# A change to a kernel

A Trainium2 kernel in raw Bass. Each change is traced through the code before it is run; then its result is given, and at the end why.

## The inputs

From the reference program:

~~~python
D_MODEL = 1024
BATCH = 1
SEQ = 256
DEPTH = 2
GRID_W = 64
CTX_LEN = 256
POS_BASE = 10000.0
LN_EPS = 1e-6
SSM_HEADS = 24
SSM_HEAD_DIM = 64
D_INNER = SSM_HEADS * SSM_HEAD_DIM
SSM_GROUPS = 4
HEADS_PER_GROUP = SSM_HEADS // SSM_GROUPS
SSM_STATE = 128
CONV_W = 5
CONV_CH = D_INNER + 2 * SSM_GROUPS * SSM_STATE
CHUNK = 128
FOURIER_GROUPS = 4
FOURIER_GROUP_DIM = 256
FOURIER_W = FOURIER_GROUPS * FOURIER_GROUP_DIM
N_BRANCH = 2
OFF_XBC = D_INNER
OFF_DT = OFF_XBC + CONV_CH
OFF_FOUR = OFF_DT + 2 * SSM_HEADS
OFF_GATE = OFF_FOUR + FOURIER_W
N_IN = OFF_GATE + N_BRANCH * D_MODEL
N_EXPERTS = 64
TOP_K = 8
N_EXPERT_GROUPS = 8
TOPK_GROUPS = 4
EXPERT_FF = 256
SHARED_FF = 256
ROUTE_SCALE = 2.5
MOE_BLOCK = 128
DEEPNORM_ALPHA = (2 * DEPTH) ** 0.25
DEEPNORM_BETA = (8 * DEPTH) ** -0.25
kernel_name = 'hybrid_ssd_fourier_moe_diffusion_block'
~~~

The reference program's inputs, by name, type and shape:

~~~text
x: float32 [1, 256, 1024]
c: float32 [1, 1024]
ctx: float32 [1, 256, 1024]
c_ctx: float32 [1024]
w_ada: float32 [2, 1024, 6144]
b_ada: float32 [2, 6144]
w_in: float32 [2, 1024, 7216]
conv_w: float32 [2, 5, 2560]
conv_b: float32 [2, 2560]
dt_bias: float32 [2, 2, 24]
a_log: float32 [2, 2, 24]
d_skip: float32 [2, 24]
ssm_norm_w: float32 [2, 1536]
w_br_ssm: float32 [2, 1536, 1024]
w_br_four: float32 [2, 1024, 1024]
w_out: float32 [2, 1024, 1024]
ln1_g: float32 [2, 1024]
ln1_b: float32 [2, 1024]
ln2_g: float32 [2, 1024]
ln2_b: float32 [2, 1024]
router_w: float32 [2, 1024, 64]
router_bias: float32 [2, 64]
w1: float32 [2, 64, 1024, 256]
w3: float32 [2, 64, 1024, 256]
w2: float32 [2, 64, 256, 1024]
ws1: float32 [2, 1024, 256]
ws3: float32 [2, 1024, 256]
ws2: float32 [2, 256, 1024]
~~~

## The kernel

This version passes the check below. Parts that the changes do not touch are left out, as marked.

~~~python
import concourse.bass as bass
from concourse import mybir
import numpy as np
from contextlib import ExitStack
F32 = mybir.dt.float32
I32 = mybir.dt.int32
ACT = mybir.ActivationFunctionType
ALU = mybir.AluOpType
AX = mybir.AxisListType
P = 128
D = 1024
KD = D // P
SEQ = 256
NT = SEQ // P
DEPTH = 2
# ... lines 16 to 37 left out
SW = 256
NSLOT = 4
# ... lines 40 to 86 left out
CALLS = [(0, 1, True), (0, 0, True), (1, 1, False), (1, 0, True)]
TILES = {0: [0, 1], 1: [2, 3]}
MOE_TILES = {0: [2, 3, 0, 1], 1: [0, 1]}
ADA_W = 512
ADA_WIDE = 4
ADA_LATE = 16
NEXT_RING = 3
LATE_CALLS = (0, 3)
AHEAD = 3
BETWEEN = 1
# ... lines 97 to 117 left out
    for kind, j in main:
# ... lines 119 to 131 left out
SLAB_NO = {s: n for n, s in enumerate(SLABS)}
# ... lines 133 to 142 left out
class Stage:
    def __init__(self, sem, counts):
        self.sem, self.counts = sem, counts
    def at(self, m, k):
        assert 0 < k <= self.counts[m]
        return sum(self.counts[:m]) + k
    def all(self, m):
        return sum(self.counts[:m + 1])
def hybrid_block_kernel(nc, ins, consts, dfts, grid, out, scratch):
    ctx = ExitStack()
    with ctx:
        def sb(name, shape, dt=F32):
            return ctx.enter_context(nc.sbuf_tensor(name, shape, dt))
        def sem(name):
            return ctx.enter_context(nc.semaphore(name))
        def stage(name, full, part=0):
            return Stage(sem(name), [full if f else part for _, _, f in CALLS])
# ... lines 160 to 164 left out
        modc = sb("modc", [P, 48, 2])
# ... lines 166 to 169 left out
        par = sb("par", [P, 180])
# ... lines 171 to 177 left out
        arena = sb("arena", [P, 39728])
        used = [0]
        def carve(n, at=None):
            o = used[0] if at is None else at
            if at is None:
                used[0] += n
            assert o + n <= 39728, (o, n)
            return arena[:, o:o + n]
        ring = [carve(KD * SW).rearrange("p (k n) -> p k n", n=SW) for _ in range(NSLOT)]
        uT = carve(KD * SEQ).rearrange("p (k t) -> p k t", k=KD)
# ... lines 188 to 229 left out
        ada_at = NSLOT * KD * SW + KD * SEQ
# ... lines 231 to 234 left out
        w13r = [w[:, 0:4 * D].rearrange("p (a r) -> p a r", a=2) for w in ew]
        w13 = [w[:, 0:4 * D].rearrange("p (a k n) -> p k a n", a=2, k=KD) for w in ew]
        w2s = [w[:, 4 * D:6 * D].rearrange("p (k n) -> p k n", k=2) for w in ew]
        yall = [arena[:, o:o + TOPK * D].rearrange("p (j n) -> p j n", j=TOPK) for o in (0, 10 * D)]
        u2T_at = used[0]
        u2T = carve(KD * 4 * P).rearrange("p (k t) -> p k t", k=KD)
        macc = carve(4 * D).rearrange("p (t n) -> p t n", t=4)
        AW = KD * ADA_W
        xg_at = used[0]
        xg = [carve(D) for _ in range(2)]
        xTe_at = used[0]
        xTe = [carve(D).rearrange("p (k t) -> p k t", k=KD) for _ in range(2)]
# ... lines 247 to 250 left out
        ysb = [carve(D) for _ in range(2)]
        gat = carve(4 * TOPK).rearrange("p (t j) -> p t j", t=4)
        ln2_at = used[0]
        ln2x = carve(2 * D).rearrange("p (b n) -> p b n", b=2)
        diag_at = [xg_at + sum(ON_PE[0][:i]) * P for i in range(5)]
# ... lines 256 to 262 stand in the diff
        gdiag = [arena[:, o:o + D] for o in (xTe_at, xTe_at + D)]
        onep = [arena[:, o:o + D].rearrange("p (j q) -> p j q", j=TOPK) for o in (xTe_at, xTe_at + D, ysb_at, ysb_at + D)]
        onec = [arena[:, ln2_at + i * TOPK * HALF:ln2_at + (i + 1) * TOPK * HALF].rearrange("p (j c) -> p j c", j=TOPK) for i in range(4)]
# ... lines 266 to 269 left out
        cube = arena[:, cube_at:cube_at + TOPK * NE]
        tabT = carve(P)
        fcum, hcum, nfull, nhalf, hfrom, limit = (carve(NE) for _ in range(6))
        small = [carve(2 * NGRP) for _ in range(6)]
# ... lines 274 to 280 stand in the diff
        idg = sb("idg", [P, 4], I32)
        ids = sb("ids", [P, 4], I32)
# ... lines 283 to 286 left out
        psum = ctx.enter_context(nc.psum_tensor("psum", [P, 8, 512], F32))
        bank = [psum[:, i, :] for i in range(8)]
# ... lines 289 to 294 left out
        s_tp_par = sem("params_transposed")
        s_parc = sem("params_ready")
        s_lnrow = sem("lnrow_in")
        s_lnrow_free = sem("lnrow_used")
        s_ada = [sem(f"ada_in{i}") for i in range(4)]
        s_ada_mm = sem("ada_product")
        s_ada_row = sem("ada_row")
        s_ada_tp = sem("ada_transposed")
        s_modc = sem("modulation_ready")
# ... lines 304 to 306 left out
        s_chain = sem("dve_chain")
        s_achain = sem("act_chain")
# ... lines 309 to 315 stand in the diff
        t_ctp = stage("conv_transposed", 8, 8)
        t_xs = stage("conv_token_major", 8, 8)
        t_ex = stage("dt_halves_copied_then_exp_then_cumulated_exp_then_inverse_dt", 4, 3)
        t_dt = stage("dt_raw_scaled_cumulated_decay", 4, 4)
        t_acp = stage("dt_folded_then_cumulated_product", 2, 2)
        t_w = Stage(sem("weighted_x_ready"), [16 if c[1] else 8 for c in CALLS])
        t_stp = Stage(sem("state_product"), [16 if c[1] else 8 for c in CALLS])
        t_st = Stage(sem("state_ready"), [16 if c[1] else 8 for c in CALLS])
        t_f1 = stage("dft_feature_product", 4, 0)
        t_f1c = stage("dft_feature_ready", 4, 0)
        t_f2 = stage("dft_token_product", 4, 0)
        t_f2c = stage("dft_token_ready", 4, 0)
        t_ctm = stage("cumulated_heads_then_gate_rows_product", 2, 0)
        t_wo = stage("first_tile_of_out_product", 2, 0)
        t_ctc = stage("cumulated_heads_copied", 1, 0)
        t_cto = stage("cumulated_heads_stored", 32, 0)
        t_rin = [stage(f"cumulated_rows_in{b}", 128, 0) for b in range(2)]
        t_sc = stage("scores_product", 8, 0)
        t_seg = stage("backward_segments_ready", 8, 0)
        t_exp = stage("decay_matrix", 16, 0)
# ... lines 336 to 362 left out
        e = [{n: sem(f"e_{n}{l}") for n in e_names} for l in range(DEPTH)]
        e_w = [[sem(f"e_w{l}{i}") for i in range(MSLOT)] for l in range(DEPTH)]
        e_w2 = [[sem(f"e_w2{l}{i}") for i in range(MSLOT)] for l in range(DEPTH)]
        e_g = [[sem(f"e_g{l}{i}") for i in range(2)] for l in range(DEPTH)]
        e_s = [[sem(f"e_s{l}{i}") for i in range(2)] for l in range(DEPTH)]
        e_yin = [sem(f"results_in{q}") for q in range(TOPK // 2)]
        e_comb = [sem(f"e_comb{l}") for l in range(DEPTH)]
        s_shift = sem("token_table")
        s_idg = [sem(f"gather_index{l}") for l in range(DEPTH)]
        s_ids = [sem(f"scatter_index{l}") for l in range(DEPTH)]
        s_passed = sem("pool_passed")
        e_diag = sem("gate_diagonals_of_tokens")
        e_sum = sem("results_summed")
        s_out = sem("out_stored")
# ... lines 377 to 383 stand in the diff
        def _(sp):
            sp.dma_start(craw[:, 0, :], ins["c"][0].rearrange("(p k) -> p k", k=KD)).then_inc(s_c, 16)
# ... lines 386 to 398 left out
            def params(l):
                if l:
                    sp.wait_ge(s_parc, 2 * l)
# ... lines 402 to 410 left out
                for o, n, src in hp:
                    sp.dma_start(hpar[:, o:o + n], src.to_broadcast([P, n])).then_inc(s_par, 16)
            def modulation(l, j):
                wsrc = ins["w_ada"][l].rearrange("(p k) n -> p k n", k=KD)
                if l and j >= NEXT_RING:
                    sp.wait_ge(s_ada_mm, wide_no(l, j - NEXT_RING))
                sp.dma_start(wide[l][j % len(wide[l])], wsrc[:, :, j * ADA_W:(j + 1) * ADA_W]).then_inc(s_ada[j], 16)
            def slab(m, kind, j):
# ... lines 419 to 423 left out
                if kind == "ada":
                    c0 = ADA_WIDE * ADA_W + j * SW
                    sp.dma_start(slot, ins["w_ada"][l].rearrange("(p k) n -> p k n", k=KD)[:, :, c0:c0 + SW]).then_inc(s_slab_in[n % NSLOT], 16)
# ... lines 427 to 444 left out
            def load_rows(m, it):
# ... lines 446 to 454 left out
                for d in range(2):
                    h0 = d * HEADS + g * HPG
                    sp.dma_start(seg[it % 2][d], scratch["cum"][c:c + 1, h0:h0 + HPG, :].to_broadcast([P, HPG, P])).then_inc(t_rin[it % 2].sem, 16)
# ... lines 458 to 469 left out
            def post_norm_rows(l, g, b, which):
# ... lines 471 to 474 left out
                sp.dma_start(lnrow[:, 0, :], ins[g][l:l + 1, :].to_broadcast([P, D])).then_inc(s_lnrow, 16)
                sp.dma_start(lnrow[:, 1, :], ins[b][l:l + 1, :].to_broadcast([P, D])).then_inc(s_lnrow, 16)
            norm = 0
            for l in range(DEPTH):
# ... lines 479 to 503 left out
                sp.dma_start(rbias[:, :], ins["router_bias"][l:l + 1, :].to_broadcast([P, NE])).then_inc(s["router_in"], 16)
                sp.dma_start(w13r[2][:, 0, :].rearrange("p (k n) -> p k n", k=KD), ins["ws1"][l].rearrange("(k p) n -> p k n", p=P)).then_inc(s["shared_in"], 16)
                sp.dma_start(w13r[2][:, 1, :].rearrange("p (k n) -> p k n", k=KD), ins["ws3"][l].rearrange("(k p) n -> p k n", p=P)).then_inc(s["shared_in"], 16)
                sp.dma_start(ew[2][:, 4 * D:6 * D], ins["ws2"][l].rearrange("(p k) n -> p (k n)", p=P)).then_inc(s["shared_in"], 16)
# ... lines 508 to 518 left out
                if l == 0:
                    sp.wait_ge(s_ada_mm, wide_no(1, ADA_WIDE - 1))
# ... lines 521 to 527 left out
                def down_in(ex, b):
                    sp.dma_start(ew[b][:, 4 * D:6 * D], ins["w2"][l, bass.ds(ex, 1), :, :].rearrange("a (p k) n -> p (a k n)", p=P)).then_inc(e_w2[l][b], 16)
# ... lines 530 to 579 left out
        def _(pe):
# ... lines 581 to 583 left out
            def sum_result(lc, i):
                banks = ((3, 4), (5, 6), (0, 1), (2, 7))[i]
                pe.wait_ge(e_diag, i + 1 + (nt0 if lc else 0))
                if i == 3:
                    pe.wait_ge(s_parc, 3)
# ... lines 589 to 595 left out
            for l in range(DEPTH):
                pe.wait_ge(s_csil, 2)
                def fourth_products(o, w, j, n):
                    lo = 2 * (ADA_LATE - 1 - j)
                    for k in range(KD):
                        q = 32 * (k % 4)
                        i_ = mm(o[q:q + 32, :], csil[:, k, lo:lo + 32], w[:, k, :], start=j == 0 and k < 4, stop=j == n - 1 and k >= 4,
                                skip_group_check=True)
                    return i_
                def fold(o, part, n, w):
# ... lines 606 to 628 stand in the diff
                def heads_product(m):
                    for c in range(NT):
# ... lines 631 to 633 left out
                def state_products(m, full, lo, hi):
                    for i in range(max(lo, 0), min(hi, t_st.counts[m])):
# ... lines 636 to 646 left out
                def u_transposes(m, t):
                    pe.wait_ge(t_lnx.sem, t_lnx.at(m, t + 1))
                    for k in range(KD):
                        last = tp(psum[:, 3 + 2 * t + k // 4, (k % 4) * P:(k % 4 + 1) * P], lnx_of[m][:, t, k * P:(k + 1) * P], ident)
                    last.then_inc(t_utp.sem, 1)
                def u2_transposes(i):
                    pe.wait_ge(s["u2_normed"], of(l, "u2_normed", i + 1))
                    if i:
                        pe.wait_ge(s["u2_ready"], of(l, "u2_ready", KD * i))
# ... lines 656 to 671 stand in the diff
                        pe.wait_ge(s_slab_in[n % NSLOT], 16 * (n // NSLOT + 1))
                        if b >= 2 and kind != "bsb":
                            who, cnt = freed(b - 2)
                            pe.wait_ge(s_read[who], cnt)
                        return ring[n % NSLOT], bank[b % 2].rearrange("p (a t) -> p a t", a=2)
                    def channel_major(kind, j, rhs, ks, between=None):
# ... lines 678 to 683 stand in the diff
                                    last.then_inc(s_slab, 1)
                                if between:
# ... lines 686 to 728 left out
                    def late_fold():
                        pe.wait_ge(s_ada_row, late_sum(m))
                        fold(bank[6], late_part, SW // P, 2 * ADA_LATE)
                    def late_ada(kind, j):
# ... lines 733 to 735 left out
                        no = SLAB_NO[(m, "ada", n)]
                        pe.wait_ge(s_slab_in[no % NSLOT], 16 * (no // NSLOT + 1))
                        fourth_products(bank[3][:, 0:SW], ring[no % NSLOT], n, ADA_LATE).then_inc(s_slab, 1)
# ... lines 739 to 744 stand in the diff
                                        conv_transpose(m - 1, 6 + LAST_TRANSPOSES.index(n_))
                                    if n_ >= STATE_FROM and (n_ - STATE_FROM) % 4 == 0:
                                        p_ = (n_ - STATE_FROM) // 4
                                        state_products(m - 1, False, p_, p_ + 1)
                            channel_major("four", j, uT, KD, between)
                            late_ada("four", j)
                    if m == 2:
                        pe.wait_ge(e_comb[0], 5)
                    def dt_halves():
                        w, _ = begin("dt", 0)
                        o = bank[BANK_NO[(m, "dt", 0)] % 2]
                        for k in range(KD // 2):
                            for h in range(2):
                                last = mm(o[h * HALF:(h + 1) * HALF, 0:SEQ], w[:, h * (KD // 2) + k, 0:HALF], uT[:, h * (KD // 2) + k, :],
                                          start=k == 0, stop=k == KD // 2 - 1, skip_group_check=True)
                        last.then_inc(s_slab, 1)
                    def dt_fold(done):
                        if done == 4:
# ... lines 763 to 768 left out
                    def early_products(j):
                        def between(done):
# ... lines 771 to 776 left out
                            if not full and j == 7 and done == 12:
                                pe.wait_ge(t_uT.sem, t_uT.at(AHEAD, 2))
# ... lines 779 to 800 left out
                    if full:
# ... lines 802 to 833 left out
                        if m == 0:
                            pe.wait_ge(s_const, 48)
# ... lines 836 to 842 stand in the diff
                        token_dft(GROUPS - 1)
                    if full:
# ... lines 845 to 987 left out
                def slot_table():
                    for i in range(nt):
                        pe.wait_ge(s["onehots"], of(l, "onehots", 2 * i + 2))
                        for j in range(TOPK):
                            c = slice(j % 2 * HALF, (j % 2 + 1) * HALF)
# ... lines 993 to 997 left out
                if nt == 4:
# ... lines 999 to 1002 left out
                    logits(1)
                    logits(2)
# ... lines 1005 to 1015 stand in the diff
                    shared_ht(1)
# ... lines 1017 to 1023 stand in the diff
                    def second_tile():
# ... lines 1025 to 1119 left out
            for i in range(len(MOE_TILES[DEPTH - 1])):
                sum_result(DEPTH - 1, i)
        @block.scalar
        def _(act):
# ... lines 1124 to 1130 left out
            act.wait_ge(s_csil, 1)
            for v in range(2):
# ... lines 1133 to 1147 stand in the diff
                    def u_copies(m, t):
                        v = CALLS[m][1]
                        act.wait_ge(t_utp.sem, t_utp.at(m, t + 1))
                        for k in range(KD):
# ... lines 1152 to 1159 stand in the diff
                        s_ = (m, kind, j)
                        act.wait_ge(s_slab, SLAB_NO[s_] + 1)
# ... lines 1162 to 1176 left out
                    def conv_out(j):
# ... lines 1178 to 1180 left out
                        a_(dst, src, ACT.Copy).then_inc(t_xs.sem, 1)
                    def late_copy(kind, j):
# ... lines 1183 to 1185 left out
                        a_(late_part, bank[3][:, 0:SW], ACT.Copy).then_inc(s_ada_row, 1)
                    if full:
                        for j in range(4):
                            src = product("four", j)
                            a_(fT[:, 2 * j:2 * j + 2, :], src.rearrange("p (a t) -> p a t", a=2), ACT.Copy).then_inc(s_read["act"], 1)
                            late_copy("four", j)
                    a_(dt_part, product("dt", 0)[:, 0:SEQ], ACT.Copy).then_inc(t_ex.sem, 1)
                    act.wait_ge(t_dt.sem, t_dt.at(m, 1))
                    a_(sp[1], sp[0], ACT.Exp, scale=-1.0).then_inc(t_ex.sem, 1)
# ... lines 1195 to 1200 left out
                    for j in range(nx):
# ... lines 1202 to 1204 left out
                        for a in range(2):
                            ch = 2 * j + a
                            last = a_(cacc[:, ch % 4, :], src[:, a * SEQ:(a + 1) * SEQ], ACT.Identity,
                                      scale=par[:, 60 + 2 * 20 + ch:61 + 2 * 20 + ch], bias=par[:, 160 + ch:161 + ch])
# ... lines 1209 to 1226 left out
                    if full:
                        act.wait_ge(t_ex.sem, t_ex.at(m, 3))
                        link(a_(sp[1], sp[0], ACT.Ln))
                        a_(sp[2], sp[1], ACT.Exp, scale=-1.0).then_inc(t_ex.sem, 1)
                        for j in range(6):
                            src = product("z", j)
                            a_(zs[:, :, j * SW:(j + 1) * SW], src.rearrange("p (c n) -> p c n", c=NT), ACT.Silu).then_inc(s_read["act"], 1)
                            if j == 0:
                                act.wait_ge(t_ctm.sem, t_ctm.at(m, 1))
                                a_(cumT[0:HALF, :, :], bank[2][0:HALF, 0:NT * P].rearrange("p (c l) -> p c l", c=NT), ACT.Copy).then_inc(t_ctc.sem, 1)
                            late_copy("z", j)
                        for g in range(GROUPS):
# ... lines 1239 to 1242 left out
                            a_(fA[:, g % 2, :, :], psum[:, b0:b0 + 2, 0:2 * FH], ACT.Copy).then_inc(t_f1c.sem, 1)
                        log_dt = sp[0]
                        def decay(it):
# ... lines 1246 to 1248 left out
                            for r in range(HPG):
                                i_ = a_(f[:, r, :], f[:, r, :], ACT.Relu, scale=-1.0, bias=acu[:, c, h0 + r:h0 + r + 1])
# ... lines 1251 to 1253 left out
                            for r in range(HPG):
                                i_ = a_(f[:, r, :], f[:, r, :], ACT.Exp, scale=-1.0, bias=log_dt[:, c, h0 + r:h0 + r + 1])
                            i_.then_inc(t_exp.sem, 1)
# ... lines 1257 to 1272 left out
                        def normed_out(k):
                            c, b = k // 3, k % 3
                            act.wait_ge(t_ytp.sem, t_ytp.at(m, k + 1))
                            for a in range(4):
                                ch = 4 * b + a
                                last = a_(ynT[:, ch, c * P:(c + 1) * P], bank[2 + 5 * (k % 2)][:, a * P:(a + 1) * P], ACT.Copy,
                                          scale=par[:, 48 + ch:49 + ch])
# ... lines 1280 to 1288 left out
                        a_(grow[:, 0, :], psum[:, 3:5, :].rearrange("p b n -> p (b n)"), ACT.Copy).then_inc(t_gr.sem, 1)
                z, nt = e[l], len(MOE_TILES[l])
                def u2_copies(i):
                    v = MOE_TILES[l][i] // 2
                    act.wait_ge(s["u2_transposed"], of(l, "u2_transposed", i + 1))
                    for k in range(KD):
                        a_(u2T[:, k, i * P:(i + 1) * P], psum[:, 3 + k // 4, (k % 4) * P:(k % 4 + 1) * P], ACT.Identity,
                           scale=modc[:, 32 + k, v:v + 1], bias=modc[:, 24 + k, v:v + 1]).then_inc(s["u2_ready"], 1)
                def g2_copy(v):
                    act.wait_ge(s["g2_rows"], of(l, "g2_rows", v + 1))
                    a_(grow[:, v, :], psum[:, 0:2, :].rearrange("p b n -> p (b n)"), ACT.Copy).then_inc(s["g2_ready"], 1)
                def scores_and_back(i):
# ... lines 1301 to 1303 left out
                    a_(macc[:, i, :], psum[:, 5:7, :].rearrange("p b n -> p (b n)"), ACT.Copy).then_inc(s["back_copied"], 1)
# ... lines 1305 to 1309 left out
                def shared_out(i):
                    if i < nt // 2:
                        act.wait_ge(s["shared_y"], of(l, "shared_y", i + 1))
                    else:
# ... lines 1314 to 1320 stand in the diff
                if nt == 4:
                    u2_copies(0)
# ... lines 1323 to 1331 left out
                else:
                    u2_copies(0)
                    g2_copy(0)
                    scores_and_back(0)
                    u2_copies(1)
# ... lines 1337 to 1343 stand in the diff
                    shared_silu(2)
                    shared_out(1)
# ... lines 1346 to 1348 left out
                a_(tabT, bank[7][:, 0:P], ACT.Copy).then_inc(s["table_copied"], 1)
# ... lines 1350 to 1357 left out
                def x_copy(i, b):
                    act.wait_ge(z["xt_tp"], i + 4)
                    act.wait_ge(z["up"], i + 1)
                    a_(xTe[b][:, 0:4, :], bank[2].rearrange("p (k t) -> p k t", k=4), ACT.Copy).then_inc(z["xt_act"], 1)
# ... lines 1362 to 1368 left out
                with act.Fori(0, ROUNDS[l]) as ii:
                    def step(u):
                        with act.If(n > ii * UNR + u):
                            for b in range(2):
# ... lines 1373 to 1380 left out
                                a_(ysb[b][:, 0:512], bank[5], ACT.Copy).then_inc(z["y_act"], 1)
# ... lines 1382 to 1385 left out
        def _(dve):
# ... lines 1387 to 1400 left out
            def statistics(src):
                for hlf in range(2):
                    i_ = V.bn_stats(stat[:, hlf, :], src[:, hlf * 512:(hlf + 1) * 512])
                link(i_)
                link(V.bn_aggr(mv[:, :], stat[:, :, :].rearrange("p a b -> p (a b)")))
            def norm(dst, src, last=None):
                statistics(src)
                inverse_root(mv[:, 1:2], 1.0)
                i_ = V.tensor_scalar(dst, src, mv[:, 0:1], rsq[:, 3:4], ALU.subtract, ALU.mult)
                if last is None:
                    link(i_)
                else:
                    i_.then_inc(last, 1)
# ... lines 1414 to 1419 left out
            def modulate(lo, hi, src, wide_by):
                n = (hi - lo) // wide_by
                for c in range(wide_by):
                    last = V.tensor_tensor(modc[:, lo + c:hi:wide_by, :], src[:, 2 * n * c:2 * n * (c + 1)].rearrange("p (j v) -> p j v", v=2),
                                           par[:, lo + c:hi:wide_by].unsqueeze(2).to_broadcast([P, n, 2]), ALU.add)
                link(last)
                plain = [o for o in (8, 32) if lo <= o < hi]
                for o in plain:
                    i_ = V.tensor_scalar(modc[:, o:o + 8, :], modc[:, o:o + 8, :], 1.0, None, ALU.add)
                    if o == plain[-1]:
                        i_.then_inc(s_modc, 1)
                    else:
                        link(i_)
# ... lines 1433 to 1435 left out
                norm(lnx[:, t, :], xres[:, TILES[1][t], :], t_lnx.sem)
            which = 0
# ... lines 1438 to 1453 stand in the diff
                banks = ((3, 4), (5, 6), (0, 1), (2, 7))[i]
                k = ON_PE[l][i]
                acc, y = macc[:, i, :], yall[i % 2]
                dve.wait_ge(e_yin[k // 2], 16 * done)
                dve.wait_ge(e_yin[TOPK // 2 - 1], 16 * done)
# ... lines 1459 to 1462 left out
                dve.wait_ge(e_sum, done)
                for half in range(2):
                    c = slice(half * 512, (half + 1) * 512)
                    if k < TOPK - 1:
                        i_ = V.tensor_tensor(acc[:, c], acc[:, c], bank[banks[half]], ALU.add)
                    else:
                        i_ = V.scalar_tensor_tensor(acc[:, c], y[:, k, c], gat[:, i, k:k + 1], bank[banks[half]], ALU.mult, ALU.add)
                i_.then_inc(e_comb[l], 1)
# ... lines 1471 to 1482 left out
            for l in range(DEPTH):
# ... lines 1484 to 1493 left out
                for m, (cl, stream, full) in enumerate(CALLS):
# ... lines 1495 to 1503 left out
                    bias = hpar[:, 0:48].unsqueeze(1).to_broadcast([P, NT, 48])
                    V.tensor_tensor(sp[2], src, bias, ALU.add).then_inc(s_read["dve"], 1)
# ... lines 1506 to 1518 left out
                    V.tensor_tensor(adt[:, :, :], dtv[:, :, :], aneg[:, :].unsqueeze(1).to_broadcast([P, NT, 48]), ALU.mult).then_inc(t_dt.sem, 1)
# ... lines 1520 to 1526 left out
                    for j in range(10 if full else 8):
# ... lines 1528 to 1531 left out
                        for tap in (0, 1, 3, 4):
                            sh = tap - CONVW // 2
                            lo, hi = max(0, -sh), min(SEQ, SEQ - sh)
                            for a in range(2):
                                ch = 2 * j + a
                                dst = cacc[:, ch % 4, lo:hi]
                                i_ = V.scalar_tensor_tensor(dst, src[:, a * SEQ + lo + sh:a * SEQ + hi + sh],
                                                            par[:, 60 + tap * 20 + ch:61 + tap * 20 + ch], dst, ALU.mult, ALU.add)
                                if tap == 4 and a == 1:
                                    i_.then_inc(t_cv.sem, 1)
# ... lines 1542 to 1553 left out
                        if m == AHEAD - 1 and j >= 3 and j < 5:
                            norm(lnx_of[AHEAD][:, j - 3, :], xres[:, TILES[CALLS[AHEAD][1]][j - 3], :], t_lnx.sem)
# ... lines 1556 to 1559 left out
                    def state_round(i, d, c, g, dst, prev):
# ... lines 1561 to 1563 left out
                        V.tensor_tensor(wst[:, i % 2, :].rearrange("p (h d) -> p h d", h=HPG),
                                        xs[:, c, g * GW:(g + 1) * GW].rearrange("p (h d) -> p h d", h=HPG),
                                        dec[:, c, h0:h0 + HPG].unsqueeze(2).to_broadcast([P, HPG, HD]), ALU.mult).then_inc(t_w.sem, 1)
                    def state_add(i, d, c, g, dst, prev):
# ... lines 1568 to 1570 left out
                        hsl = slice(g * HPG, (g + 1) * HPG)
                        if prev is None:
                            V.tensor_copy(dst[:, hsl, :], src).then_inc(t_st.sem, 1)
                        else:
                            link(V.tensor_tensor(dst[:, hsl, :], prev[:, hsl, :],
                                                 ecd[:, c, h0:h0 + HPG].unsqueeze(2).to_broadcast([P, HPG, HD]), ALU.mult))
# ... lines 1577 to 1588 left out
                        rounds += [(1, 0, g, st[1][0], st[1][1]) for g in range(4)]
                    state_pass(rounds, 0)
# ... lines 1591 to 1597 stand in the diff
                        dve.wait_ge(t_ex.sem, t_ex.at(m, 4))
                        link(V.tensor_tensor(sp[2], sp[0], sp[2], ALU.mult))
# ... lines 1600 to 1602 left out
                        def head(it):
# ... lines 1604 to 1606 left out
                            for r in range(HPG):
                                h = HEADS + g * HPG + r
                                i_ = V.tensor_scalar(v[:, r, :], v[:, r, :], from_row[:, c, h:h + 1], log_dt[:, c, h:h + 1], ALU.subtract, ALU.min)
                            i_.then_inc(t_seg.sem, 1)
# ... lines 1611 to 1629 left out
                        def tail(it):
# ... lines 1631 to 1647 left out
                            i_ = V.tensor_tensor(zz, y0, zz, ALU.mult)
                            if g == GROUPS - 1:
                                i_.then_inc(t_h.sem, 1)
# ... lines 1651 to 1677 left out
                    if full:
# ... lines 1679 to 1683 left out
                        for k in range(KD):
                            V.tensor_scalar(lnx[:, 0, k * P:(k + 1) * P], ident, modc[:, 16 + k, stream:stream + 1], None, ALU.mult).then_inc(t_gd.sem, 1)
# ... lines 1686 to 1694 left out
                        if CALLS[m + 1:m + 2] and CALLS[m + 1][0] == l:
                            for t in range(NT):
                                norm(lnx[:, t, :], xres[:, TILES[CALLS[m + 1][1]][t], :], t_lnx.sem)
# ... lines 1698 to 1701 left out
                        for t in range(NT):
# ... lines 1703 to 1713 left out
                            i_ = post_norm(row, xres[:, row, :], which)
                            if t == NT - 1:
                                i_.then_inc(s_lnrow_free, 1)
# ... lines 1717 to 1831 left out
                def place_tokens(between=None):
# ... lines 1833 to 1851 left out
                    for i in range(nt):
                        i_ = V.max(slot8[:, i, :], key[:, i, :])
# ... lines 1854 to 1860 left out
                def one_hot(i):
# ... lines 1862 to 1867 left out
                    V.tensor_tensor(onep[i], cst[:, C_STEP:C_STEP + P].unsqueeze(1).to_broadcast([P, TOPK, P]),
                                    slotp[:, i, :].unsqueeze(2).to_broadcast([P, TOPK, P]), ALU.is_equal).then_inc(s["onehots"], 1)
# ... lines 1870 to 1955 left out
                for i, t in enumerate(MOE_TILES[l]):
                    for j in range(ON_PE[l][i]):
                        i_ = V.tensor_scalar(diag[i][:, j, :], ident, gat[:, i, j:j + 1], None, ALU.mult)
                    i_.then_inc(e_diag, 1)
# ... lines 1960 to 2033 left out
_INS = ["x", "c", "ctx", "c_ctx", "w_ada", "b_ada", "w_in", "conv_w", "conv_b", "dt_bias", "a_log", "d_skip",
        "ssm_norm_w", "w_br_ssm", "w_br_four", "w_out", "ln1_g", "ln1_b", "ln2_g", "ln2_b",
        "router_w", "router_bias", "w1", "w3", "w2", "ws1", "ws3", "ws2"]
def kernel(**inputs):
    import numpy as _np
# ... lines 2039 to 2045 left out
        return nc.dram_tensor(name, a.shape, _mybir.dt.from_np(a.dtype), kind="ExternalInput").ap()
    for name in _INS:
# ... lines 2048 to 2053 stand in the diff
        ins[name] = dram("in_" + name, a)
    pack, dfts, grid = host_constants()
    consts, dfts, grid = dram("const_pack", pack), dram("const_dft", dfts), dram("const_grid", grid)
    out = nc.dram_tensor("out_0", (1, SEQ, D), F32, kind="ExternalOutput").ap()
    scratch = {
        "cum": nc.dram_tensor("cumulated", (NT, 2 * HEADS, P), F32, kind="Internal").ap(),
        "u2": [nc.dram_tensor(f"tokens{l}", (len(MOE_TILES[l]) * P, D), F32, kind="Internal").ap() for l in range(DEPTH)],
        "y": [nc.dram_tensor(f"results{l}", (len(MOE_TILES[l]) * P * TOPK, D), F32, kind="Internal").ap() for l in range(DEPTH)],
# ... lines 2062 to 2065 left out
~~~

## The check

Each version is built for the chip and then run in the instruction-level simulator with its race detector on. The run must end, and the outputs must be finite and agree with the reference within bounds. A version can fail by a data race, a semaphore race, a deadlock, NaN or inf, wrong values, a read of memory that it has not written, or a refusal by the build. The simulator fills memory that was never written with NaN and refuses most reads of bytes that still belong to an earlier tile.

## Change 1, to the kernel above

~~~diff
--- before.py
+++ after.py
@@ -256,7 +256,8 @@
         diag = [arena[:, diag_at[i]:diag_at[i + 1]].rearrange("p (j q) -> p j q", q=P) for i in range(4)]
         wide_at = {0: [ada_at + b * AW for b in range(ADA_WIDE)], 1: [b * AW for b in range(NEXT_RING)]}
         wide = {l: [arena[:, o:o + AW].rearrange("p (k n) -> p k n", n=ADA_W) for o in wide_at[l]] for l in range(DEPTH)}
-        wide_part = {0: arena[:, ada_at + ADA_WIDE * AW:ada_at + ADA_WIDE * AW + ADA_W]}
+        part_at = ada_at + ADA_WIDE * AW
+        first_part = [arena[:, part_at + b * ADA_W:part_at + (b + 1) * ADA_W] for b in range(2)]
         rw = carve(KD * NE).rearrange("p (k e) -> p k e", k=KD)
         rbias = carve(NE)
         msk = carve(4 * NE).rearrange("p (t e) -> p t e", t=4)
@@ -274,7 +275,7 @@
         plan = carve(16)
         slot8 = carve(4 * TOPK).rearrange("p (t j) -> p t j", t=4)
         slotp, slotc = (carve(4 * TOPK).rearrange("p (t j) -> p t j", t=4) for _ in range(2))
-        wide_part[1] = carve(ADA_W)
+        next_part = carve(ADA_W)
         sloti = [sb(f"sloti{k}", [P, 4, TOPK], I32) for k in range(3)]
         tbl = sb("tbl", [P, NB + UNR], I32)
         tblg = sb("tblg", [P, NB + UNR], I32)
@@ -309,7 +310,7 @@
         s_pchain = sem("pool_chain")
         t_lnx = stage("u_normed", 2, 2)
         t_utp = stage("u_transposed", 2, 2)
-        t_uT = stage("u_ready", 2, 2)
+        t_uT = Stage(sem("u_ready"), [KD, 2, 2, 2])
         t_acc = stage("conv_first_tap", 10, 8)
         t_cv = stage("conv_done", 10, 8)
         t_cs = stage("conv_silu", 10, 8)
@@ -377,7 +378,11 @@
         block = ctx.enter_context(nc.Block())
         def wide_no(l, j):
             return j + 1 + (ADA_WIDE if l else 0)
-        EARLY_SUM, LATE_SUM, NEXT_SUM, LAST_SUM = 1, 2, 3, 4
+        LATE_SUM, NEXT_SUM, LAST_SUM = (ADA_WIDE + k for k in (1, 2, 3))
+        def first_modulation(l):
+            return ADA_WIDE + 2 * l
+        def all_modulations(l):
+            return first_modulation(l) + 1
         def late_sum(m):
             return LATE_SUM if m == LATE_CALLS[0] else LAST_SUM
         @block.sync
@@ -606,23 +611,29 @@
                     for c in range(n):
                         i_ = mm(o[:, w * c:w * (c + 1)], part[:, c * P:(c + 1) * P], fold4[:, 0:w], start=True, stop=True)
                     i_.then_inc(s_ada_tp, 1)
-                def wide_product(o, nl, j):
-                    pe.wait_ge(s_ada[j], 16 * (nl + 1))
-                    fourth_products(o, wide[nl][j % len(wide[nl])], j, ADA_WIDE).then_inc(s_ada_mm, 1)
-                def wide_fold(o, nl, no):
-                    pe.wait_ge(s_ada_row, no)
-                    fold(o, wide_part[nl], ADA_W // P, 2 * ADA_WIDE)
+                def next_product(o, j):
+                    pe.wait_ge(s_ada[j], 32)
+                    fourth_products(o, wide[1][j % NEXT_RING], j, ADA_WIDE).then_inc(s_ada_mm, 1)
+                def next_fold(o):
+                    pe.wait_ge(s_ada_row, NEXT_SUM)
+                    fold(o, next_part, ADA_W // P, 2 * ADA_WIDE)
+                def first_product(j):
+                    pe.wait_ge(s_ada[j], 16)
+                    if j >= 2:
+                        pe.wait_ge(s_ada_row, j - 1)
+                    fourth_products(bank[j % 2], wide[0][j], 0, 1).then_inc(s_ada_mm, 1)
+                def first_fold(j):
+                    pe.wait_ge(s_ada_row, j + 1)
+                    if j == 1:
+                        pe.wait_ge(s_parc, 1)
+                    if j >= 2:
+                        pe.wait_ge(s_modc, j - 1)
+                    fold(bank[2 + 5 * (j % 2)][:, 0:8], first_part[j % 2], ADA_W // P, 2)
                 def params_transposed():
                     pe.wait_ge(s_par, 16 * 7 * (l + 1))
                     tp(bank[7][:, 0:60], praw[0:60, 0, :], ident[0:60, 0:60])
                     tp(bank[7][:, 60:180], praw[0:120, 1, :], ident[0:120, 0:120]).then_inc(s_tp_par, 1)
-                if l == 0:
-                    for j in range(ADA_WIDE):
-                        wide_product(bank[0], 0, j)
-                        if j == 1:
-                            params_transposed()
-                    wide_fold(bank[2], 0, EARLY_SUM)
-                else:
+                if l:
                     sum_result(0, 0)
                     params_transposed()
                     sum_result(0, 1)
@@ -656,16 +667,28 @@
                     for k in range(KD):
                         last = tp(psum[:, 3 + k // 4, (k % 4) * P:(k % 4 + 1) * P], ln2x[:, i % 2, k * P:(k + 1) * P], ident)
                     last.then_inc(s["u2_transposed"], 1)
+                if l == 0:
+                    first_product(0)
+                    params_transposed()
+                    first_fold(0)
+                    u_transposes(0, 0)
+                    first_product(1)
+                    u_transposes(0, 1)
+                    first_fold(1)
+                    first_product(2)
+                    first_fold(2)
+                    first_product(3)
                 for m, (cl, stream, full) in enumerate(CALLS):
                     if cl != l:
                         continue
                     uT, mT = uT_of[m], mT_of[m]
-                    if m not in (AHEAD, BETWEEN):
+                    if m not in (0, AHEAD, BETWEEN):
                         for t in range(NT):
                             u_transposes(m, t)
                             if m == AHEAD - 1:
                                 sum_result(0, 2 + t)
-                    pe.wait_ge(t_uT.sem, t_uT.at(m, 2))
+                    if m:
+                        pe.wait_ge(t_uT.sem, t_uT.at(m, 2))
                     def begin(kind, j):
                         n = SLAB_NO[(m, kind, j)]
                         b = BANK_NO[(m, kind, j)]
@@ -678,6 +701,8 @@
                         w, o = begin(kind, j)
                         for a in range(2):
                             for k in range(ks):
+                                if (m, kind, j, a) == (0, "four", 0, 0):
+                                    pe.wait_ge(t_uT.sem, t_uT.at(0, k + 1))
                                 last = mm(o[:, a, :], w[:, k, a * P:(a + 1) * P], rhs[:, k, :],
                                           start=k == 0, stop=k == ks - 1, skip_group_check=True)
                                 if (a, k) == (1, ks - 1):
@@ -739,6 +764,8 @@
                     if full:
                         for j in range(4):
                             def between(done):
+                                if (m, j, done) == (0, 0, 2):
+                                    first_fold(3)
                                 if m == AHEAD:
                                     n_ = 2 * KD * j + done
                                     if n_ in LAST_TRANSPOSES:
@@ -836,7 +863,7 @@
                         feature_dft(0)
                         pe.wait_ge(t_st.sem, t_st.all(m))
                         if m in LATE_CALLS:
-                            pe.wait_ge(s_modc, 2 * l + 2)
+                            pe.wait_ge(s_modc, all_modulations(l))
                         for g in range(1, GROUPS):
                             feature_dft(g)
                             token_dft(g - 1)
@@ -1005,11 +1032,11 @@
                     u2_transposes(3)
                     logits(3)
                     for j in range(ADA_WIDE - 1):
-                        wide_product(bank[3], 1, j)
+                        next_product(bank[3], j)
                     g2_rows(1)
                     count_tokens()
                     shared_up(0)
-                    wide_product(bank[3], 1, ADA_WIDE - 1)
+                    next_product(bank[3], ADA_WIDE - 1)
                     shared_up(1, experts_to_row)
                     shared_ht(0)
                     shared_down(0)
@@ -1017,7 +1044,7 @@
                     shared_up(2)
                     shared_down(1)
                     slot_table()
-                    wide_fold(bank[3], 1, NEXT_SUM)
+                    next_fold(bank[3])
                     shared_up(3)
                     pe.sem_inc(z["down"], 1)
                 else:
@@ -1133,15 +1160,36 @@
                 last = a_(csil[:, :, 2 * ADA_LATE - 2 + v], craw[:, v, :], ACT.Silu)
             last.then_inc(s_csil, 1)
             for l in range(DEPTH):
-                def wide_copy(src, nl):
-                    act.wait_ge(s_ada_mm, wide_no(nl, ADA_WIDE - 1))
-                    a_(wide_part[nl], src, ACT.Copy).then_inc(s_ada_row, 1)
+                def next_copy(src):
+                    act.wait_ge(s_ada_mm, wide_no(1, ADA_WIDE - 1))
+                    a_(next_part, src, ACT.Copy).then_inc(s_ada_row, 1)
+                def first_copy(j):
+                    act.wait_ge(s_ada_mm, wide_no(0, j))
+                    if j >= 2:
+                        act.wait_ge(s_ada_tp, j - 1)
+                    a_(first_part[j % 2], bank[j % 2], ACT.Copy).then_inc(s_ada_row, 1)
+                def first_u_copies(j):
+                    act.wait_ge(s_modc, j + 1)
+                    for k in (2 * j, 2 * j + 1):
+                        for t in range(NT):
+                            last = a_(uT[:, k, t * P:(t + 1) * P], psum[:, 3 + 2 * t + k // 4, (k % 4) * P:(k % 4 + 1) * P],
+                                      ACT.Identity, scale=modc[:, 8 + k, CALLS[0][1]:CALLS[0][1] + 1], bias=modc[:, k, CALLS[0][1]:CALLS[0][1] + 1])
+                        last.then_inc(t_uT.sem, 1)
+                if l == 0:
+                    first_copy(0)
                 act.wait_ge(s_tp_par, l + 1)
                 a_(par[:, :], bank[7][:, 0:180], ACT.Copy).then_inc(s_parc, 1)
                 link(a_(aneg[:, :], hpar[:, 48:96], ACT.Exp))
                 a_(aneg[:, :], aneg[:, :], ACT.Copy, scale=-1.0).then_inc(s_parc, 1)
                 if l == 0:
-                    wide_copy(bank[0], 0)
+                    first_copy(1)
+                    act.wait_ge(t_utp.sem, t_utp.at(0, 2))
+                    first_u_copies(0)
+                    first_u_copies(1)
+                    first_copy(2)
+                    first_u_copies(2)
+                    first_copy(3)
+                    first_u_copies(3)
                 for m, (cl, stream, full) in enumerate(CALLS):
                     if cl != l:
                         continue
@@ -1152,8 +1200,8 @@
                             last = a_(uT_of[m][:, k, t * P:(t + 1) * P], psum[:, 3 + 2 * t + k // 4, (k % 4) * P:(k % 4 + 1) * P],
                                       ACT.Identity, scale=modc[:, 8 + k, v:v + 1], bias=modc[:, k, v:v + 1])
                         last.then_inc(t_uT.sem, 1)
-                    act.wait_ge(s_modc, 2 * l + 1)
-                    if m != AHEAD:
+                    act.wait_ge(s_modc, first_modulation(l))
+                    if m not in (0, AHEAD):
                         for t in range(NT):
                             u_copies(m, t)
                     def product(kind, j):
@@ -1314,7 +1362,7 @@
                         act.wait_ge(z["down"], 4 + i - nt)
                     act.wait_ge(s[f"u2_stored{i}"], of(l, f"u2_stored{i}", 16))
                     a_(macc[:, i, :], psum[:, 5:7, :].rearrange("p b n -> p (b n)"), ACT.Copy).then_inc(s["shared_out"], 1)
-                act.wait_ge(s_modc, 2 * l + 2)
+                act.wait_ge(s_modc, all_modulations(l))
                 for v in range(nt // 2):
                     for k in range(KD):
                         a_(gdiag[v][:, k * P:(k + 1) * P], ident, ACT.Copy, scale=modc[:, 40 + k, v:v + 1]).then_inc(s["g2_diag"], 1)
@@ -1337,7 +1385,7 @@
                     scores_and_back(1)
                 shared_silu(0)
                 if nt == 4:
-                    wide_copy(bank[3], 1)
+                    next_copy(bank[3])
                 shared_silu(1)
                 if nt == 4:
                     shared_out(0)
@@ -1438,16 +1486,22 @@
             def first_modulations(l):
                 dve.wait_ge(s_parc, 2 * l + 2)
                 if l == 0:
-                    dve.wait_ge(s_ada_tp, EARLY_SUM)
-                    modulate(0, 16, bank[2][:, 0:32], ADA_W // P)
+                    for j in range(ADA_WIDE):
+                        src = bank[2 + 5 * (j % 2)][:, 0:8].rearrange("p (c v) -> p c v", v=2)
+                        shift, scale = slice(2 * j, 2 * j + 2), slice(KD + 2 * j, KD + 2 * j + 2)
+                        dve.wait_ge(s_ada_tp, j + 1)
+                        V.tensor_tensor(modc[:, shift, :], src[:, 0:2, :], par[:, shift].unsqueeze(2).to_broadcast([P, 2, 2]), ALU.add)
+                        V.scalar_tensor_tensor(modc[:, scale, :], src[:, 2:4, :], 1.0, par[:, scale].unsqueeze(2).to_broadcast([P, 2, 2]),
+                                               ALU.add, ALU.add).then_inc(s_modc, 1)
                 else:
                     modulate(0, 16, modc[:, 0:16, :].rearrange("p j v -> p (j v)"), 1)
-                dve.wait_ge(s_modc, 2 * l + 1)
+                dve.wait_ge(s_modc, first_modulation(l))
             def next_modulation():
                 dve.wait_ge(s_ada_tp, NEXT_SUM)
                 n = ADA_W // P
                 for c in range(n):
-                    i_ = V.tensor_copy(modc[:, c:16:n, :], bank[3][:, 8 * c:8 * (c + 1)].rearrange("p (j v) -> p j v", v=2))
+                    lo = KD * (c // 2)
+                    i_ = V.tensor_copy(modc[:, lo + c % 2:lo + KD:2, :], bank[3][:, 8 * c:8 * (c + 1)].rearrange("p (j v) -> p j v", v=2))
                 link(i_)
             def add_results(l, i):
                 t, done = MOE_TILES[l][i], i + 1 + (nt0 if l else 0)
@@ -1591,7 +1645,7 @@
                     if m in LATE_CALLS:
                         dve.wait_ge(s_ada_tp, late_sum(m))
                         modulate(16, 48, bank[6][:, 0:4 * ADA_LATE], SW // P)
-                        dve.wait_ge(s_modc, 2 * l + 2)
+                        dve.wait_ge(s_modc, all_modulations(l))
                     if full:
                         dsk = hpar[:, 96:120]
                         log_dt, from_row = sp[0], sp[1]
@@ -2048,6 +2102,9 @@
         a = _np.ascontiguousarray(inputs[name])
         if name == "dt_bias" or name == "a_log":
             a = a.reshape(DEPTH, 2, HEADS)
+        if name == "w_ada":
+            lead = a[:, :, 0:2 * D].reshape(DEPTH, D, 2, ADA_WIDE, ADA_W // 2).transpose(0, 1, 3, 2, 4)
+            a = _np.concatenate([lead.reshape(DEPTH, D, 2 * D), a[:, :, 2 * D:]], 2)
         if name == "w_br_four":
             a = a.reshape(DEPTH, GROUPS, 2, P, D)
             a = _np.stack([a[:, :, 0], a[:, :, 1, ::-1]], 2).reshape(DEPTH, D, D)
~~~

### Trace

1. Hunks in order.
 - `wide_part[0]` becomes `first_part`, two 512-column buffers. `wide_part[1]` becomes `next_part`, same carve.
 - `t_uT` counts become [8, 2, 2, 2].
 - `LATE_SUM, NEXT_SUM, LAST_SUM` become 5, 6, 7. `first_modulation(l)` is 4, 6 and `all_modulations(l)` is 5, 7.
 - PE: `first_product` (banks 0/1) and `first_fold` (banks 2/7); the layer-0 prologue interleaves them with `u_transposes` (banks 3-6). The t_uT wait for m=0 goes into "four" j=0, a=0. `first_fold(3)` goes into `between`.
 - ACT: `first_copy`, `first_u_copies`; `u_copies` skipped for m=0.
 - DVE: four small modulations, and a new index map in `next_modulation`.
 - Host: the first 2048 columns of `w_ada` are reordered.

2. Space. `ada_at` = 4·2048 + 2048 = 10240. `part_at` = 10240 + 4·4096 = 26624, so the buffers are 26624-27136 and 27136-27648, inside 39728. Does a live buffer share the second 512 columns? The carves around that address are left out. For later users: DVE passes `dve.wait_ge(s_ada_tp, j + 1)` with j=3 before its layer-0 call work, and ACT's first slab copy follows PE's whole first slab, which contains fold 3. Those two engines are closed; an unseen early DMA or prologue tenant cannot be judged.

3. Product contents. `fourth_products(bank, wide[0][j], 0, 1)` has lo = 30. The silu columns sit at 30+v, so they land in rows v of each 32-row quadrant. start is true for k<4 and stop for k>=4, so each quadrant gets two accumulating products. `fold(..., 4, 2)` uses `fold4[:, 0:2]` and puts block c into columns 2c and 2c+1. The width 8 of `[:, 0:8]` matches.

4. Host order. `reshape(DEPTH, D, 2, 4, 256).transpose(0, 1, 3, 2, 4)` makes slab j equal to shift columns 256j..256j+255, then scale columns of the same range. Blocks c=0,1 are modc indices 2j, 2j+1; c=2,3 are 8+2j, 9+2j. DVE takes `src[:, 0:2, :]` to `shift` and `src[:, 2:4, :]` to `scale`; j=3 gives 6:8 and 14:16. The bias in `par` stays in natural order and is indexed by those slices. Late slabs start at column 2048, untouched by the reorder.

5. The plus one. The old `modulate(0, 16, ...)` added 1.0 to indices 8..15. The new operation computes (src + 1.0) + par for the scales. It has one PSUM tensor input and one SBUF tensor input, with fp32 SBUF output, so the one-PSUM-input limit of the Trainium skill (PSUM — Partial Sum Buffer) holds.

6. Layer 1 mapping. `next_product` still stacks j at row 2j+v, so block c occupies 8c..8c+7 as (j, v). `lo = KD * (c // 2)` and offset c%2, step 2 give c=0: 0,2,4,6; c=1: 1,3,5,7; c=3: 9,11,13,15. That is the order which `modulate(0, 16, modc..., 1)` consumes. Four destinations match four j. `s_ada[j]` 32 equals the old 16·2.

7. Banks 0 and 1. Product 2 overwrites bank 0 after `s_ada_row` >= 1, which is copy 0; product 3 overwrites bank 1 after >= 2, copy 1. Could slab 0 overwrite bank 0 before copy 2? `first_fold(2)` waited for `s_ada_row` >= 3 earlier on PE. Could the next slab overwrite bank 1 before copy 3? `first_fold(3)` waits for 4 inside the first slab.

8. Banks 2 and 7. Parameters are transposed into bank 7; fold 1 waits `s_parc` >= 1, the ACT copy out. Fold 2 into bank 2 waits `s_modc` >= 1; fold 3 into bank 7 waits >= 2. The DVE increment sits on the second of the two reads of the bank; it is a later operation in a strict FIFO queue. The two write disjoint modc columns, and the increment's operation also passes the pipeline behind the first: the Vector engine page says the next operation does not start until the pipe empties, with an exception for operations that are not held. Are these exempt? First operation: PSUM and SBUF inputs, SBUF output, all starting at quadrant 0, so neither is held. The FIFO queue still executes and writes them in sequence, and the second is the same length with one ALU operation more; no printed line or page lets it overtake. This remains the thinnest ordering.

9. `first_part`. Copy 2 overwrites buffer 0 after `s_ada_tp` >= 1; copy 3 buffer 1 after >= 2. The reads by folds wait `s_ada_row` j+1. One engine increments each of these semaphores, so no other increment can meet the waits.

10. Deadlock run. ACT: copy 0, par copy, aneg, copy 1, wait for two transposes, u copies 0. PE: product 0, parameters, fold 0, transposes t=0, product 1, transposes t=1, fold 1. DVE normalises before `which = 0`, so `t_lnx` reaches 2 without a modulation. Fold 1 needs row 2 and parc 1, both ahead of ACT's first blocking need. DVE j=0 raises modc to 1, j=1 to 2. ACT u copies 0, 1 run; copy 2 needs product 3rd (ada_mm 3) and tp 1. PE product 2 needed only row 1, so fold 2 gets row 3. DVE raises modc to 3, ACT does u copies 2, then copy 3 (ada_mm 4, tp 2).

11. Does fold 3 inside the first slab close a cycle? By done = 2 PE has needed, of t_uT, only 1 or 2 (3 at most), from modc 1 (2 at most). Fold 3 needs row 4 and modc 2, reachable by step 10 with no slab product. DVE then makes modc 4, ACT does k = 6 and 7, t_uT 8. The call of `between` is left out; n_ counts in units finer than 4, so done = 2 is met.

12. The removed wait `t_uT.at(m, 2)` for m=0 also protected banks 3-6 and 2/7. In a=0 the slab waits for k+1 up to 8, so ACT has read all of banks 3-6 and DVE has read both fold banks. `late_ada` to bank 3 comes after. Only the fold, in bank 7, runs before that point, and `start=True` clears bank 7's bits alone, leaving slab 0's sum in bank 0.

13. `t_uT` totals: m=0 gives 8 increments, one per k after both t. For m=1, `at(1, 2)` = 10. A left-out wait on `at(0, 2)` would be weak; none is printed.

14. Counters. `s_modc`: 4, late 5, layer 1 first 6, last 7, matching both helpers. `s_ada_row` and `s_ada_tp`: 4, then 5 (m=0), 6 (next), 7 (m=3), matching. `s_ada_mm` still makes four per layer, so `wide_no` holds.

15. Names. `first_u_copies` uses `uT`, the carved buffer; PE uses `uT_of[0]`, whose definition is left out, as is any local `uT` in the scalar function.

16. No fault follows from the printed lines. The riskiest new access is PE reading uT slice by slice while ACT still writes later slices, closed by `pe.wait_ge(t_uT.sem, t_uT.at(0, k + 1))`. Unseen tenants of columns 27136-27648 remain the residual risk. The forecast is that the version should pass.

Verdict before the run: it passes the check (chance of passing: 80 in 100).

### Result

The version passed the check. It also gave the right result on a Trainium2 chip.

## Why change 1 passed

A near version failed with a data race:

~~~text
PsumBankConflict: PSUM bank conflict (core 0): PE WRITE(psum) and the earlier DVE READ(psum) both use PSUM bank 2, partitions 0-31, and nothing orders them: the earlier instruction is DVE instruction #26 and engine PE is only synchronized with DVE instructions through #24.
[cut]
~~~

From that version to this one:

~~~diff
--- before.py
+++ after.py
@@ -625,5 +625,9 @@
                 def first_fold(j):
                     pe.wait_ge(s_ada_row, j + 1)
-                    fold(bank[2][:, 8 * j:8 * j + 8], first_part[j % 2], ADA_W // P, 2)
+                    if j == 1:
+                        pe.wait_ge(s_parc, 1)
+                    if j >= 2:
+                        pe.wait_ge(s_modc, j - 1)
+                    fold(bank[2 + 5 * (j % 2)][:, 0:8], first_part[j % 2], ADA_W // P, 2)
                 def params_transposed():
                     pe.wait_ge(s_par, 16 * 7 * (l + 1))
@@ -1484,5 +1488,5 @@
                 if l == 0:
                     for j in range(ADA_WIDE):
-                        src = bank[2][:, 8 * j:8 * j + 8].rearrange("p (c v) -> p c v", v=2)
+                        src = bank[2 + 5 * (j % 2)][:, 0:8].rearrange("p (c v) -> p c v", v=2)
                         shift, scale = slice(2 * j, 2 * j + 2), slice(KD + 2 * j, KD + 2 * j + 2)
                         dve.wait_ge(s_ada_tp, j + 1)
~~~

The change is most exposed where PE writes a small fold into a PSUM bank that DVE still reads. `fold(bank[2 + 5 * (j % 2)][:, 0:8], ...)` sends folds 0 and 2 to bank 2 and folds 1 and 3 to bank 7.

Reuse is closed by `pe.wait_ge(s_modc, j - 1)`: fold 2 waits for 1, fold 3 for 2. DVE raises `s_modc` on the `scalar_tensor_tensor`, the second of its two reads of that bank. Fold 1 enters bank 7 after `pe.wait_ge(s_parc, 1)`, raised by ACT's copy of the transposed parameters out of that bank.

The near version put all four folds at `bank[2][:, 8 * j:8 * j + 8]`, with only `s_ada_row` before each. Its columns are disjoint, yet the message reports a PE write and DVE read #26 in bank 2, partitions 0-31, with PE synchronized only through #24. The pair is not named; likely it is a later fold against DVE's read of an earlier one.

The message counts by bank and partitions. The PSUM skill page agrees: different columns of one bank and quadrant still collide, and the chip raises an error without stalling. The near version on a chip is not run.

The trace in hindsight. Step 8 decided it: bank reuse is held by `s_parc` and `s_modc`.

Step 10 is false in "both ahead of ACT's first blocking need": row 2 comes from `first_copy(1)`, behind ACT's waits for `s_csil` 1, `s_ada_mm` 1, `s_tp_par` 1 and `s_ada_mm` 2. It is also false in "PE product 2 needed only row 1": `first_product` also waits for `s_ada[2]` at 16. Neither closes a cycle.

Left-out lines or guesses carry step 2 (other users of 27136-27648, where DVE's first modulations are called), step 11 (the values of `done`), steps 7 and 12 (the first slab's bank) and step 15 (`uT`). The passing run removes these doubts for this build.

To carry over. When one PSUM result is split into small ones that another engine reads between the writes, check each write against the reader's last access by bank and quadrant, since disjoint columns do not separate them. Where a bank is reused, find what orders the write after the reader's last access, such as a wait on the reader's own increment.
